# A change to a kernel

A Trainium2 kernel in raw Bass. Each change is traced through the code before it is run; then its result is given, and at the end why.

## The inputs

From the reference program:

~~~python
D_MODEL = 1024
BATCH = 1
SEQ = 256
DEPTH = 2
BLOCK_Q = 128
EPS = 1e-6
NEG = -1e30
D_FF = 2816
MLA_HEADS = 8
MLA_Q_RANK = 256
MLA_KV_RANK = 128
MLA_NOPE = 64
MLA_ROPE = 32
MLA_V = 64
ROPE_THETA = 10000.0
SWA_HEADS = 8
SWA_KV_HEADS = 2
SWA_HD = 64
SWA_WINDOW = 128
NSA_HEADS = 8
NSA_KV_HEADS = 2
NSA_HD = 64
NSA_CMP_LEN = 32
NSA_CMP_STRIDE = 16
NSA_CMP_HIDDEN = 128
NSA_SEL_LEN = 64
NSA_TOPK = 16
NSA_WINDOW = 512
NSA_FORCE = 1e4
DIFF_HEADS = 4
DIFF_HD = 64
N_BUCKETS = 32
MAX_DIST = 128
N_BIAS_HEADS = SWA_HEADS + NSA_HEADS + DIFF_HEADS
N_BRANCH = 4
BRANCH_W = 512
IN_COLS = sum(COL_SIZES)
N_MIXERS = 2
N_ATTN_LAYERS = (DEPTH + 1) // 2
N_RET_LAYERS = DEPTH // 2
NORM_EPS = 1e-6
N_NORMS = 6
DILATED_GROUPS = ((128, 1), (512, 4), (2048, 16))
N_GROUPS = len(DILATED_GROUPS)
H_A = 16
DH_A = 64
D_A = H_A * DH_A
ATTN_IN_COLS = N_GROUPS * 3 * D_A
BLK = 64
NEG_INF = -1e30
NUM_BUCKETS = 32
REL_MAX_DISTANCE = 1024
H_R = 4
DK_R = D_MODEL // H_R
D_V = H_R * DV_R
def setup_inputs(seed=0):
    out = dict(first_inputs(seed))
    for name, value in second_inputs(seed + 1).items():
        if name != "x":
            out[name + "_2"] = value
    return out
def setup_inputs(seed=0):
    import zlib
    import numpy as np
    out = dict(_drawn_inputs(seed))
    spreads = {}
    factors = {'mla_q_norm': 5.474, 'swa_sinks': 3.882}
    for name, (base, spread) in spreads.items():
        noise = np.random.default_rng([zlib.crc32(name.encode()), seed]).standard_normal(out[name].shape)
        drawn = base * np.exp(spread * noise) if base else spread * noise
        out[name] = jnp.asarray(drawn.astype(out[name].dtype))
    for name, factor in factors.items():
        out[name] = (out[name] * factor).astype(out[name].dtype)
    return out
~~~

## The kernel

This version passes the check below. Parts that the changes do not touch are left out, as marked.

~~~python
from contextlib import ExitStack
import math
import numpy as np
import concourse.bass as bass
from concourse import mybir
F32 = mybir.dt.float32
BF16 = mybir.dt.bfloat16
F32R = mybir.dt.float32r
ALU = mybir.AluOpType
ACT = mybir.ActivationFunctionType
AX_X = mybir.AxisListType.X
P = 128
SEQ = 256
TT = SEQ // P
D = 1024
KD = D // P
DEPTH = 2
D_FF = 2816
FT = D_FF // P
EPS = 1e-6
NEG = -1e30
SLOT = 3072
NS = 4
A_COLS = 384
T_PER_SLOT = SLOT // D
MLA_H, NOPE, ROPE, MLA_V = 8, 64, 32, 64
# ... lines 27 to 31 left out
N_BUCKETS, MAX_DIST = 32, 128
# ... lines 33 to 37 left out
T_SQ, T_SK, T_NQ, T_CMP, T_KS, T_KW, T_DQ, T_DK, N_T = 0, 4, 5, 9, 11, 12, 13, 17, 21
# ... lines 39 to 45 left out
C_FFN = FT
C_T = N_T // T_PER_SLOT
C_A = 4
C_WO = 3
T_SLOTS = [4, 5, 7, 8, 10, 12, 13]
S_MLA, S_W1, S_W1_2, S_MERGE_0, S_MERGE_1, S_GATE_0, S_MERGE_3, S_GATE_1, S_BRANCH_2, S_WO = 6, 9, 11, 14, 18, 22, 23, 27, 29, 31
C_MIX = S_WO + C_WO
C_LAYER = 2 * C_FFN + C_MIX
TILE_ORDER = ([T_CMP, T_CMP + 1] + [T_SQ + n for n in range(4)] + [T_SK] + [T_NQ + n for n in range(4)]
              + [T_KS, T_KW] + [T_DQ + n for n in range(4)] + [T_DK + n for n in range(4)])
C_DIL = 3 * 8 + C_WO
C_RET_QK, C_RET_V, C_RET_O = 6, 16, 6
C_RET = C_RET_QK + C_RET_V + C_RET_O
N_SLOTS = DEPTH * C_LAYER + 4 * C_FFN + C_DIL + C_RET
# ... lines 60 to 68 left out
SPLIT_SLOTS = [c for c in range(N_SLOTS) if SLOT_KIND[c] != RAW]
SPLIT_INDEX = {c: k for k, c in enumerate(SPLIT_SLOTS)}
def _bucket_5(dist):
    n = np.maximum(dist, 0)
    half = N_BUCKETS // 2
# ... lines 74 to 76 left out
def _bucket_2(rel):
    half, exact = NB2 // 2, NB2 // 4
# ... lines 79 to 126 left out
def build(nc, stream, x_rows, norm_gT_2, gains_2, table_2, pick_2, ret_const, decay, norm_gT, mla_gT, sinks, posT, lam, subln, table_1, consts, flip_dram, pick_1, out):
    ctx = ExitStack()
    with ctx:
        def sb(name, shape, dt=F32):
            return ctx.enter_context(nc.sbuf_tensor(name, shape, dt))
        def sem(name):
            return ctx.enter_context(nc.semaphore(name))
        ring = sb("ring", [P, NS, SLOT])
        ring_offset = nc.sbuf_base - NS * SLOT * 4
        ring_lo = nc.alloc_sbuf_tensor_at("ring_lo", [P, NS, SLOT], F32R, offset=ring_offset, align_bytes=32)
        ring_hi = sb("ring_hi", [P, 2, SLOT], F32R)
        h = sb("h", [P, TT, D])
        xn = sb("xn", [P, TT, D])
        uT = sb("uT", [P, KD, 2, SEQ], F32R)
        uTh, uTl = uT[:, :, 0, :], uT[:, :, 1, :]
        hid_hi = sb("hid_hi", [P, 2, SEQ], F32R)
        hid_lo = sb("hid_lo", [P, 2, SEQ], F32R)
# ... lines 144 to 151 left out
        norm_g = sb("norm_g", [P, DEPTH, 3, KD])
# ... lines 153 to 159 left out
        h_sq = sb("h_sq", [P, TT])
        r_tok = sb("r_tok", [P, TT])
        y_sq = sb("y_sq", [P, TT, 2])
# ... lines 163 to 169 stand in the diff
        lg = sb("lg", [P, 5, 8])
        stats = sb("stats", [P, 4, 6])
# ... lines 172 to 183 left out
        ident = at["ident"]
# ... lines 185 to 195 left out
        mT_2 = flatY[:, 0:KD * SEQ].rearrange("p (k t) -> p k t", k=KD)
# ... lines 197 to 218 left out
        gain_rows = [gains[:, n, :] for n in range(5)] + [flatY[:, 2048:3072], flatY[:, 3072:4096]]
        flatM = mlaT_all[:, :, :].rearrange("p a b -> p (a b)")
        mT = flatM[:, 0:2048].rearrange("p (k t) -> p k t", k=KD)
# ... lines 222 to 247 left out
        yT_2 = flatM[:, :].rearrange("p (k t) -> p k t", k=16)
# ... lines 249 to 252 left out
        ps = ctx.enter_context(nc.psum_tensor("ps", [P, 8, 512], F32))
        vecs_2 = nc.dram_tensor("bias_vectors_2", (16, NV_2), F32, kind="Internal").ap()
        vecs = nc.dram_tensor("bias_vectors", (21, 512), F32, kind="Internal").ap()
        weights_in = [sem(f"weights_in_{s}") for s in range(NS)]
# ... lines 257 to 267 left out
        dve_chain = sem("dve_chain")
        h_in = sem("h_in")
        part_ready = sem("part_ready")
        h_ready = sem("h_ready")
        final_added = sem("final_added")
# ... lines 273 to 279 stand in the diff
        perm_ready = sem("perm_ready")
        y_squared = sem("y_squared")
        y_mean = sem("y_mean")
        ry_ready = sem("ry_ready")
# ... lines 284 to 296 left out
        hi_ready = sem("hi_ready")
        lo_ready = sem("lo_ready")
# ... lines 299 to 325 left out
        stored_2 = sem("stored_2")
# ... lines 327 to 376 left out
        block = ctx.enter_context(nc.Block())
        H_DMAS = 4
# ... lines 379 to 384 stand in the diff
        MIX_2 = [C_DIL, C_RET]
        HEADS_2 = 16
        NS2 = HEADS_2
        def layer_slot_2(i):
            return C2 + i * (2 * C_FFN + C_DIL)
        PIECES_DIL = 2 * (N_T + TT * C_A + 8 + MLA_H)
        PIECES_RET = PIECES_DIL + 8 * 8
        RET_PIECES = [("qk", t) for t in range(16)]
        for hh in range(RH):
            RET_PIECES += [("row", hh, n) for n in range(8)] + [("turn", hh - 1, n) for n in range(2) if hh]
        RET_PIECES += [("turn", RH - 1, n) for n in range(2)]
        def ret_piece(*what):
# ... lines 397 to 404 stand in the diff
            if n < 6:
                q = qkD[:, b, n, :]
                return (bass.AP(tensor=q.tensor, offset=q.offset + P - 1, ap=[q.ap[0], [P, 2], [-1, P]]),
                        bank[:, 0:SEQ], HD ** -0.5)
            return vD[:, b, n - 6, :], bank[:, 0:A_COLS], n - 6
        def dilated_out(hp):
# ... lines 411 to 417 stand in the diff
            if what[0] == "turn":
                k = 4 * hh + 2 * n
                return yT_2[:, k:k + 2, :].rearrange("p k t -> p (k t)"), bank, None
            a, tt = n // 2, n % 2
            return (None, (hh, a, tt), bank)
# ... lines 423 to 509 left out
        def piece_copied(n):
            mine = sum(ON_ACT[:n + 1])
            return (piece_act_out, mine) if ON_ACT[n] else (piece_dve_out, n + 1 - mine)
# ... lines 513 to 548 left out
        def high(c):
            return ring_hi[:, SPLIT_INDEX[c] % 2, :]
# ... lines 551 to 585 left out
        def done_retention(g, take):
            c0 = layer_slot_2(1) + C_FFN
            end = c0 + C_RET_QK + C_RET_V
            what = RET_PIECES[g - PIECES_RET]
# ... lines 590 to 595 left out
        def _(sp):
# ... lines 597 to 606 left out
            with sp.Fori(1, rounds) as r:
                for s in range(NS):
                    sp.wait_ge(ring_used, r * NS + (s + 1 - NS))
                    load(stream[bass.ds(r * NS + s, 1), :, :].rearrange("o p n -> (o p) n"), s)
            for c in range(rounds * NS, N_SLOTS):
                sp.wait_ge(ring_used, c + 1 - NS)
                load(stream[c, :, :], c % NS)
        @block.tensor
        def _(pe):
            pending = [0]
            def weights(c, i=None):
                v = 16 * (c // NS + 1)
                pe.wait_ge(weights_in[c % NS], v if i is None else 16 * i + v)
            def slot(c):
                return ring[:, c % NS, :]
            def low(c):
                return ring_lo[:, c % NS, :]
            def split_weights(c, i=None):
                v = SPLIT_INDEX[c] + 1
                pe.wait_ge(lo_ready, v if i is None else NS * i + v)
# ... lines 627 to 635 left out
            def mm(out_, lhsT, rhs, start, stop, **kw):
                m = pe.matmul(out_, lhsT, rhs, start=start, stop=stop, **kw)
                if pending[0]:
                    m.then_inc(ring_used, pending[0])
                    pending[0] = 0
                return m
            def norm(p, banks):
                if p == 0:
# ... lines 644 to 650 stand in the diff
                            last = pe.transpose(ps[:, banks[kp], j * SEQ + tt * P:j * SEQ + tt * P + P],
                                                h[:, tt, k * P:(k + 1) * P], ident)
                            if pending[0]:
                                last.then_inc(ring_used, pending[0])
# ... lines 655 to 667 stand in the diff
                            cols, bank = slice(part * D + k * P, part * D + (k + 1) * P), ps[:, 4 + 2 * (t % 2) + part, :]
                            mm(bank, high(c)[:, cols], uT[:, k, :, :].rearrange("p a t -> p (a t)"), k == 0, False,
                               skip_group_check=True)
                            last = mm(bank[:, 0:SEQ], low(c)[:, cols], uTh[:, k, :], False, k == KD - 1,
                                      skip_group_check=True)
                    last.then_inc(gu_ready, 1)
# ... lines 674 to 699 stand in the diff
                        down(c0 + t, t, i)
                gate_up(c0 + FT - 1, FT - 1)
                down(c0 + FT - 2, FT - 2)
                down(c0 + FT - 1, FT - 1, None, True)
            def piece_bank(l, what, n):
                before = piece_before(what, n)
                if before is not None:
                    pe.wait_ge(*piece_copied(piece(l, *before)))
                return ps[:, PIECES[PIECE_INDEX[what, n]][2], :]
            def rows(l, p):
                c0 = mix_slot(l)
                for a in range(C_A):
# ... lines 712 to 715 left out
                    for ks in ((range(5), range(5, KD)) if a < 2 else (range(KD),)):
                        if ks[0] == 5:
                            pe.wait_ge(lo_back, 2 * l + a + 1)
                        for tt in range(TT):
                            for k in ks:
                                if a == 0 and tt == 0:
                                    pe.wait_ge(uT_dve_ready, KD * p + k + 1)
# ... lines 723 to 741 left out
            def tile(l, t):
                c = mix_slot(l) + T_SLOTS[t // T_PER_SLOT]
                split_weights(c)
                bank = piece_bank(l, "tile", t)
# ... lines 746 to 763 left out
            def mla_up(l):
# ... lines 765 to 769 left out
                for n in range(4):
                    bank, tt, half = piece_bank(l, "up", n), n // 2, n % 2
# ... lines 772 to 775 left out
                for n in range(4, 8):
                    bank, tt, half = piece_bank(l, "up", n), (n - 4) // 2, n % 2
# ... lines 778 to 780 left out
            def mla_heads(l, first):
# ... lines 782 to 784 left out
                for n in range(first, first + 4):
                    bank = piece_bank(l, "head", n)
# ... lines 787 to 931 left out
            def merge(l, m):
                b, ct, gate, branch, offset, o = merge_parts(m)
                c, bank = mix_slot(l) + offset, ps[:, 7 - m % 2, :]
                if m < 2:
                    pe.wait_ge(*piece_copied(piece(l, "tile", N_T - 2 + m)))
# ... lines 937 to 946 left out
                if branch:
                    if ct == 0:
                        pe.wait_ge(branch_in, COPIES_LAYER * l + COPIES_OF_BRANCH[b])
                    for k in range(4):
                        last = mm(bank[:, SEQ:2 * SEQ], slot(c)[:, o + k * P:o + (k + 1) * P], yT[b if b < 2 else 3 - b][:, k, :],
                                  k == 0, k == 3)
                last.then_inc(gb_ready, 1)
                if m == N_MERGE - 1 or merge_parts(m + 1)[4] != offset:
                    pending[0] += 1
# ... lines 956 to 985 stand in the diff
                    last = stationary_weights(bank[:, 0:SEQ], c, slice(t * D + k * P, t * D + (k + 1) * P), k,
                                              k == 0, k == KD - 1)
                last.then_inc(piece_ready, 1)
            def row_piece(g, c, tt):
                bank = piece_bank_2(g)
# ... lines 991 to 1002 left out
            def dilated_pieces(c0, hp, ns, p):
                for n in ns:
                    g = PIECES_DIL + 8 * hp + n
                    c = c0 + 3 * hp + (n // 3 if n < 6 else 2)
# ... lines 1007 to 1016 stand in the diff
                        root_row(p, 5)
                    if hp == 0 and n == 3:
                        pe.wait_ge(row_ready, p + 1)
                        for tt in range(TT):
                            last = pe.matmul(ps[:, 4, tt:tt + 1], r_row[0:1, tt * P:(tt + 1) * P], ones[0:1, 0:1],
# ... lines 1022 to 1025 left out
            def dilated_scores(s):
                hp, qt = s // 2, s % 2
                b = hp % 2
                if qt == 0:
                    pe.wait_ge(*piece_copied(PIECES_DIL + 8 * hp + 5))
# ... lines 1031 to 1051 left out
            def dilated_values(s):
                hp, qt = s // 2, s % 2
                b = hp % 2
                if qt == 0:
                    for g in (PIECES_DIL + 8 * hp + 6, PIECES_DIL + 8 * hp + 7):
                        pe.wait_ge(*piece_copied(g))
                    if hp >= 2:
                        pe.wait_ge(stored_2, hp - 1)
# ... lines 1060 to 1066 left out
            def dilated(c0, p):
                dilated_pieces(c0, 0, range(8), p)
                for s in range(NS2 + 1):
# ... lines 1070 to 1073 left out
                    hp = s // 2 + 1
                    if hp < 8:
                        dilated_pieces(c0, hp, range(4 * (s % 2), 4 * (s % 2) + 4), p)
# ... lines 1077 to 1083 stand in the diff
                    for a in range(4):
                        c = c0 + C_RET_QK + 4 * hh + a
                        split_weights(c)
                        for tt in range(TT):
                            row_piece(pc[0], c, tt)
                            pc[0] += 1
                        pending[0] += 1
                def turn(hh):
                    pe.wait_ge(ret_head, hh + 1)
                    for n in range(2):
                        bank = piece_bank_2(pc[0])
# ... lines 1095 to 1100 left out
                        pc[0] += 1
                for t in range(16):
                    c = c0 + t // 3
# ... lines 1104 to 1113 stand in the diff
                    if t % 3 == 2 or t == 15:
                        pending[0] += 1
# ... lines 1116 to 1124 left out
                def inner_values(hh):
                    for n in (6, 7):
                        pe.wait_ge(*piece_copied(ret_piece("row", hh, n)))
                    if hh == RH - 1:
                        for n in range(2):
                            pe.wait_ge(*piece_copied(ret_piece("turn", hh - 1, n)))
                    pe.wait_ge(ret_inner, hh + 1)
                    for d in range(2):
                        for it in range(TT):
                            js = [j for j in range(TT) if (j <= it if d == 0 else j >= it)]
                            for j in js:
                                last = mm(ps[:, ret_banks(hh) + 2 * d + it, :], inner[:, d, j, it * P:(it + 1) * P],
# ... lines 1137 to 1143 stand in the diff
                    if hh:
                        turn(hh - 1)
                    if hh == RH - 1:
                        for n in range(2):
                            pe.wait_ge(*piece_copied(ret_piece("turn", 0, n)))
                        project(range(0, 4))
                    inner_values(hh)
                for n in range(2):
                    pe.wait_ge(*piece_copied(ret_piece("turn", RH - 2, n)))
                project(range(4, 12))
                turn(RH - 1)
                for n in range(2):
                    pe.wait_ge(*piece_copied(ret_piece("turn", RH - 1, n)))
# ... lines 1157 to 1193 left out
        def _(act):
            def take_high(c):
                act.wait_ge(weights_in[c % NS], 16 * (c // NS + 1))
                if SPLIT_INDEX[c] >= 2:
                    act.wait_ge(ring_used, emptied_before(c))
                act.activation(split_part(c, high(c)), split_part(c, ring[:, c % NS, :]), ACT.Copy)\
                    .then_inc(hi_ready, 1)
            def take_high_back(c):
# ... lines 1202 to 1220 stand in the diff
                        return v if i is None else NS * i + v
                    v, c = FT * f + g + 1, c0 + g
                    if i is not None:
# ... lines 1224 to 1226 left out
                    act.activation(high(c)[:, 2 * D:3 * D], ring[:, c % NS, 2 * D:3 * D], ACT.Copy).then_inc(down_hi, 1)
# ... lines 1228 to 1233 left out
                    act.activation(hid_hi[:, g % 2, :], prod[:, g % 2, :], ACT.Copy).then_inc(hid_hi_ready, 1)
                    if c + 2 < N_SLOTS:
                        c += 2
                        w = 16 * (c // NS + 1)
                        act.wait_ge(weights_in[c % NS], w if i is None else 16 * i + w)
                        act.activation(high(c)[:, 0:2 * D], ring[:, c % NS, 0:2 * D], ACT.Copy).then_inc(hi_ready, 1)
# ... lines 1240 to 1246 left out
            def square_outputs(q):
                for n in range(4):
                    act.wait_ge(part_ready, 4 * q + n + 1)
                    act.activation(ps[:, 4 + n, :], ps[:, n, :], ACT.Square, scale=D ** -0.5,
                                   accum_out=y_sq[:, n // 2, n % 2:n % 2 + 1]).then_inc(y_squared, 1)
# ... lines 1252 to 1265 left out
            def dilated(c0):
# ... lines 1267 to 1272 left out
                for s in range(NS2 + 1):
# ... lines 1274 to 1279 left out
                    if s < NS2:
                        for j in range(2):
                            x = small[:, 2 * (s % 2) + j, :]
                            act.wait_ge(max_2_ready, 2 * s + j + 1)
                            act.activation(probs[:, j, :], biased_2[:, j, :], ACT.Exp, bias=x[:, 2:3],
                                           accum_out=x[:, 4:5]).then_inc(exp_2_done, 1)
# ... lines 1286 to 1289 left out
                    hp = s // 2 + 1
# ... lines 1291 to 1378 left out
            def exps(l, t):
# ... lines 1380 to 1382 left out
                for j, u in enumerate(UNITS[2 * t:2 * t + 2]):
# ... lines 1384 to 1387 left out
                    last = act.activation(p[:, P:3 * P], x[:, P:3 * P], ACT.Exp, bias=s[:, 1, j, 1:2],
                                          accum_out=s[:, 2, j, 1:2])
# ... lines 1390 to 1453 left out
            for n in range(4):
                tt, cols = n // 2, slice(512 * (n % 2), 512 * (n % 2) + 512)
                act.wait_ge(final_added, n + 1)
                act.activation(xn[:, tt, cols], h[:, tt, cols], ACT.Square, scale=D ** -0.5,
                               accum_out=y_sq[:, tt, n % 2:n % 2 + 1]).then_inc(y_squared, 1)
            for i in range(DEPTH):
# ... lines 1460 to 1467 left out
                else:
                    act.wait_ge(r_ready, 7 + 3 * i + 1)
# ... lines 1470 to 1477 left out
        def _(dve):
            chain = [0]
            def link(ins):
                chain[0] += 1
                ins.then_inc(dve_chain, 1)
                dve.wait_ge(dve_chain, chain[0])
            def take_low(c):
                dve.wait_ge(hi_ready, SPLIT_INDEX[c] + 1)
                dve.tensor_tensor(split_part(c, ring_lo[:, c % NS, :]), split_part(c, ring[:, c % NS, :]),
                                  split_part(c, high(c).bitcast(F32)), ALU.subtract).then_inc(lo_ready, 1)
            def take_low_back(c):
# ... lines 1489 to 1495 stand in the diff
                    hi = uTh[:, k, :].bitcast(F32)
                    if residues:
                        hi = hi.rearrange("p (r j) -> p j r", r=4)
                    dve.scalar_tensor_tensor(dst, src, gain[:, k:k + 1], hi, ALU.mult,
# ... lines 1500 to 1511 stand in the diff
                dve.wait_ge(row_psum, p + 1)
                src = ps[:, bank, 0:SEQ]
                if residues:
                    dve.tensor_copy(r_row[:, :].rearrange("p (r j) -> p j r", r=4),
                                    src.rearrange("p (j r) -> p j r", r=4)).then_inc(row_ready, 1)
                else:
                    dve.tensor_copy(r_row[:, :], src).then_inc(row_ready, 1)
                dve.wait_ge(row_ready, p + 1)
            def ffn(f, c0, p):
                def tile(g, i=None):
                    def later(v):
                        return v if i is None else NS * i + v
                    v, c = FT * f + g + 1, c0 + g
                    dve.wait_ge(down_hi, later(v))
# ... lines 1526 to 1532 stand in the diff
                    dve.wait_ge(gu_summed, later(v))
                    dve.tensor_tensor(gu[:, g % 2, :, :], gu[:, g % 2, :, :],
                                      r_row[:, :].rearrange("p (a c) -> p a c", a=1).to_broadcast([P, 2, SEQ]),
                                      ALU.mult).then_inc(gu_scaled, 1)
                    dve.wait_ge(silu_ready, later(v))
                    dve.tensor_tensor(prod[:, g % 2, :], sil[:, g % 2, :], gu[:, g % 2, 1, :],
                                      ALU.mult).then_inc(prod_ready, 1)
# ... lines 1540 to 1546 stand in the diff
                                          high(c)[:, 0:2 * D].bitcast(F32), ALU.subtract).then_inc(lo_ready, 1)
                tile(0)
                tile(1)
                with dve.Fori(0, (FT - 6) // NS) as i:
                    for t in range(NS):
                        tile(2 + t, i)
# ... lines 1553 to 1561 stand in the diff
                dve.wait_ge(y_squared, 4 * j + 2 * tt + 2)
                dve.scalar_tensor_tensor(y_sq[:, tt, 0:1], y_sq[:, tt, 0:1], EPS, y_sq[:, tt, 1:2], ALU.add,
                                         ALU.add).then_inc(y_mean, 1)
            def add_normed(q, gain, factor):
# ... lines 1566 to 1580 stand in the diff
                dve.wait_ge(piece_ready, g + 1)
                dst, src, factor = where(g)
                if factor is None:
# ... lines 1584 to 1590 left out
            def dilated(p):
                copy_row(p, 5, True)
                for n in range(8):
                    copy_2(PIECES_DIL + n, dilated_copy)
                    done_dilated(n, take_low)
                    if n == 3:
                        dve.wait_ge(perm_psum, 1)
                        dve.tensor_copy(r_tok[:, :], ps[:, 4, 0:TT]).then_inc(perm_ready, 1)
                later = []
                for s in range(NS2):
                    hp, qt = s // 2, s % 2
# ... lines 1602 to 1718 left out
                copies("turn", RH - 1)
            def final_norm():
# ... lines 1721 to 1731 stand in the diff
                dst, src = place
                dve.wait_ge(piece_ready, piece(l, what, n) + 1)
                dve.tensor_copy(dst, src).then_inc(piece_dve_out, 1)
# ... lines 1735 to 1755 left out
            def lambdas():
# ... lines 1757 to 1761 left out
                for l in range(DEPTH):
                    dve.tensor_reduce(nlam[:, l, 2:4], lam_prod[:, 2 * l:2 * l + 2, :],
                                      AX_X, ALU.add).then_inc(lam_sums, 1)
# ... lines 1765 to 1971 left out
            def attention(l):
# ... lines 1973 to 1977 left out
                def add(i):
# ... lines 1979 to 2005 left out
            def decay_rates():
                dve.wait_ge(decay_exp, 1)
                link(dve.tensor_scalar(lg[:, 2, :], lg[:, 1, :], -1.0, 1.0, ALU.mult, ALU.add))
                dve.tensor_scalar(lg[:, 4, :], lg[:, 2, :], -1.0, 1.0, ALU.mult, ALU.add).then_inc(decay_one_minus, 1)
# ... lines 2010 to 2017 left out
            dve.memset(ones[:, :], 1.0).then_inc(filled, 1)
# ... lines 2019 to 2022 left out
            dve.tensor_copy(vec_sb[0:13, 512:1024], ps[0:13, 2, :]).then_inc(vec_copied, 1)
            for c in range(2):
# ... lines 2025 to 2034 stand in the diff
                    take_low(layer_slot(l + 1) - C_FFN + j)
                add_output(3 * l + 1, 0.5, h_ready)
                if l == DEPTH - 1:
                    dve.memset(flatM[32:33, NV_2:NV_2 + 48], NEG).then_inc(table_2_masked, 1)
                norm(3 * l + 2, norm_g[:, l, 2, :])
                ffn(2 * l + 1, layer_slot(l + 1) - C_FFN, 3 * l + 2)
                add_output(3 * l + 2, 0.5, h_ready if l + 1 < DEPTH else final_added)
# ... lines 2042 to 2051 stand in the diff
                else:
                    retention(10)
                for j in range(2):
# ... lines 2055 to 2060 left out
        def _(pool):
            def inv_root(n_cols, needs, count, signals):
                pool.wait_ge(needs, count)
                pool.tensor_tensor(rsq[:, 0:n_cols], ssq[:, 0:n_cols], half_neg[:, 0:n_cols],
                                   ALU.pow).then_inc(signals, 1)
            def root(p):
                pool.wait_ge(h_mean, p + 1)
                pool.tensor_tensor(r_tok[:, :], h_sq[:, :], half_neg[:, 0:TT], ALU.pow).then_inc(r_ready, 1)
# ... lines 2069 to 2141 left out
                inv_root(4, ret_moments, hh + 1, ret_inv)
            output_roots(5)
            root(11)
            output_roots(6)
            for tt in range(TT):
                pool.wait_ge(h_ready, 4 * 11 + 2 * tt + 2)
                pool.dma_start(out[tt * P:(tt + 1) * P, :], h[:, tt, :]).then_inc(x_stored, 16)
            pool.wait_ge(x_stored, 32)
def lam_init(l):
    return 0.8 - 0.6 * math.exp(-0.3 * l)
def _tiles(w):
    k, n = w.shape
    return w.reshape(k // P, P, n // P, P).transpose(2, 1, 0, 3)
def pack_stream(x):
# ... lines 2156 to 2162 left out
        for part, w in enumerate((wg, wu)):
# ... lines 2164 to 2180 left out
    def row_form(w):
        nonlocal c
        for n in range(0, w.shape[1], A_COLS):
            part = w[:, n:n + A_COLS].reshape(KD, P, -1).transpose(1, 0, 2)
# ... lines 2185 to 2290 left out
~~~

## The check

Each version is built for the chip and then run in the instruction-level simulator with its race detector on. The run must end, and the outputs must be finite and agree with the reference within bounds. A version can fail by a data race, a semaphore race, a deadlock, NaN or inf, wrong values, a read of memory that it has not written, or a refusal by the build. The simulator fills memory that was never written with NaN and refuses most reads of bytes that still belong to an earlier tile.

## Change 1, to the kernel above

~~~diff
--- before.py
+++ after.py
@@ -163,7 +163,6 @@
         r_y = sb("r_y", [P, TT])
         ones = sb("ones", [P, P])
         r_row = sb("r_row", [P, SEQ])
-        diag = sb("diag", [P, TT, P])
         half_neg = sb("half_neg", [P, 8])
         small = sb("small", [P, 4, 14])
         norm_g2 = sb("norm_g2", [P, DEPTH, 3, KD])
@@ -273,7 +272,6 @@
         h_squared = sem("h_squared")
         h_mean = sem("h_mean")
         r_ready = sem("r_ready")
-        diag_ready = sem("diag_ready")
         row_psum = sem("row_psum")
         row_ready = sem("row_ready")
         perm_psum = sem("perm_psum")
@@ -379,6 +377,8 @@
         PARAM_DMAS = 6
         def layer_slot(l):
             return l * C_LAYER
+        def bank_order(q):
+            return (0, 2, 1, 3) if q < 5 else (0, 1, 2, 3)
         def mix_slot(l):
             return l * C_LAYER + C_FFN
         C2 = DEPTH * C_LAYER
@@ -397,8 +397,14 @@
             return PIECES_RET + RET_PIECES.index(what)
         def ret_banks(hh):
             return 1 if hh + 1 < RH else 4
+        def piece_psum_2(g):
+            n = g - (PIECES_DIL if g < PIECES_RET else PIECES_RET)
+            return ps[:, n - 2 if n in (2, 3) else 6 + g % 2, :]
+        def piece_before_2(g):
+            n = g - (PIECES_DIL if g < PIECES_RET else PIECES_RET)
+            return None if n < 4 else g - 4 if n < 6 else g - 2
         def dilated_copy(g):
-            n, bank = (g - PIECES_DIL) % 8, ps[:, 6 + g % 2, :]
+            n, bank = (g - PIECES_DIL) % 8, piece_psum_2(g)
             b = ((g - PIECES_DIL) // 8) % 2
             if n < 6 and n % 2:
                 return qkD[:, b, n, :], bank[:, 0:SEQ], 1.0
@@ -411,7 +417,7 @@
             return (mT_2[:, hp, :].rearrange("p (j r) -> p r j", r=4),
                     ps[:, 4 + hp % 2, 0:SEQ].rearrange("p (r j) -> p r j", r=4))
         def retention_copy(g):
-            what, bank = RET_PIECES[g - PIECES_RET], ps[:, 6 + g % 2, :]
+            what, bank = RET_PIECES[g - PIECES_RET], piece_psum_2(g)
             if what[0] == "qk":
                 return qkT[:, what[1], :], bank[:, 0:SEQ], 1.0
             hh, n = what[1:]
@@ -644,7 +650,7 @@
                     pe.wait_ge(h_in, 16 * H_DMAS)
                 for kp in range(KD // 2):
                     if p:
-                        pe.wait_ge(h_ready, 4 * p - (kp < 2))
+                        pe.wait_ge(h_ready, 4 * p - 2 * (kp < 2))
                     for j in range(2):
                         for tt in range(TT):
                             k = 2 * kp + j
@@ -655,13 +661,17 @@
                                 pending[0] = 0
                     last.then_inc(xT_ready, 1)
             def root_row(p, bank):
-                pe.wait_ge(diag_ready, p + 1)
-                pe.matmul(ps[:, bank, 0:SEQ], ones[:, :], diag[:, :, :].rearrange("p t c -> p (t c)"),
-                          start=True, stop=True).then_inc(row_psum, 1)
+                pe.wait_ge(r_ready, p + 1)
+                for tt in range(TT):
+                    last = pe.matmul(ps[:, bank, tt * P:(tt + 1) * P], r_tok[:, tt:tt + 1].to_broadcast([P, P]), ident,
+                                     start=True, stop=True)
+                last.then_inc(row_psum, 1)
             def ffn(f, c0, p, last_of_all=False):
                 def gate_up(c, t, i=None, first=False):
                     split_weights(c, i)
                     for part in range(2):
+                        if part and t == 1:
+                            pe.wait_ge(row_ready, p + 1)
                         for k in range(KD):
                             if first and part == 0:
                                 pe.wait_ge(uT_dve_ready, KD * p + k + 1)
@@ -674,26 +684,24 @@
                 def down(c, t, i=None, final=False):
                     v = FT * f + (c - c0) + 1
                     pe.wait_ge(hidden_ready, v if i is None else NS * i + v)
-                    for tt in range(TT):
-                        for half in range(2):
-                            cols = slice(2 * D + half * 512, 2 * D + half * 512 + 512)
-                            x_hi, x_lo = (x[:, t % 2, tt * P:(tt + 1) * P] for x in (hid_hi, hid_lo))
-                            for x, w in ((x_hi, high(c)), (x_hi, low(c)), (x_lo, high(c))):
-                                last = pe.matmul(ps[:, tt * 2 + half, :], x, w[:, cols], start=False,
-                                                 stop=final and x is x_lo, skip_group_check=True)
-                            if final:
-                                last.then_inc(part_ready, 1)
+                    for n in bank_order(p) if final else range(4):
+                        tt, half = n // 2, n % 2
+                        cols = slice(2 * D + half * 512, 2 * D + half * 512 + 512)
+                        x_hi, x_lo = (x[:, t % 2, tt * P:(tt + 1) * P] for x in (hid_hi, hid_lo))
+                        for x, w in ((x_hi, high(c)), (x_hi, low(c)), (x_lo, high(c))):
+                            last = pe.matmul(ps[:, n, :], x, w[:, cols], start=False,
+                                             stop=final and x is x_lo, skip_group_check=True)
+                        if final:
+                            last.then_inc(part_ready, 1)
                     if not final:
                         last.then_inc(ring_used, 1)
                     elif not last_of_all:
                         pending[0] += 1
                 gate_up(c0, 0, first=True)
-                root_row(p, 3)
                 for b in range(4):
-                    if b == 3:
-                        pe.wait_ge(row_ready, p + 1)
                     pe.matmul(ps[:, b, :], zero_bf[:, :], zero_bf[:, 0:1].to_broadcast([1, 512]),
                               start=True, stop=False, skip_group_check=True)
+                root_row(p, 7)
                 with pe.Fori(0, FT // NS) as i:
                     for t in range(NS):
                         gate_up(c0 + t + 1, t + 1, i)
@@ -956,30 +964,30 @@
             def finish_merge(l):
                 for m in range(32, N_MERGE):
                     merge(l, m)
-                out_project(mix_slot(l) + S_WO, lambda k, tt: mT[:, k, tt * P:(tt + 1) * P], KD,
+                out_project(mix_slot(l) + S_WO, lambda k, tt: mT[:, k, tt * P:(tt + 1) * P], KD, 3 * l + 1,
                             (merged, 32 * l + branches_before(32) + 1))
-            def out_project(c0, lhs, nk, blocks=None, ks=None):
+            def out_project(c0, lhs, nk, q, blocks=None, ks=None):
                 for k in range(nk) if ks is None else ks:
                     c = c0 + k // 3
                     weights(c)
                     if blocks is not None:
                         pe.wait_ge(blocks[0], blocks[1] + k)
-                    for tt in range(TT):
-                        for half in range(2):
-                            cols = slice((k % 3) * D + half * 512, (k % 3) * D + half * 512 + 512)
-                            if k == nk - 1:
-                                pe.matmul(ps[:, tt * 2 + half, :], lhs(k, tt), slot(c)[:, cols],
-                                          start=False, stop=True).then_inc(part_ready, 1)
-                            else:
-                                mm(ps[:, tt * 2 + half, :], lhs(k, tt), slot(c)[:, cols], k == 0, False)
+                    for n in bank_order(q) if k == nk - 1 else range(4):
+                        tt, half = n // 2, n % 2
+                        cols = slice((k % 3) * D + half * 512, (k % 3) * D + half * 512 + 512)
+                        if k == nk - 1:
+                            pe.matmul(ps[:, n, :], lhs(k, tt), slot(c)[:, cols],
+                                      start=False, stop=True).then_inc(part_ready, 1)
+                        else:
+                            mm(ps[:, n, :], lhs(k, tt), slot(c)[:, cols], k == 0, False)
                     if k % 3 == 2 or k == nk - 1:
                         pending[0] += 1
             def piece_bank_2(g):
-                s, v = piece_copied(g - 2)
-                pe.wait_ge(s, v)
-                return ps[:, 6 + g % 2, :]
-            def tile_piece(g, c, t, needs=None, bank=None):
-                bank = piece_bank_2(g) if bank is None else bank
+                if piece_before_2(g) is not None:
+                    pe.wait_ge(*piece_copied(piece_before_2(g)))
+                return piece_psum_2(g)
+            def tile_piece(g, c, t, needs=None):
+                bank = piece_bank_2(g)
                 for k in range(KD):
                     if needs is not None:
                         pe.wait_ge(uT_dve_ready, needs + k + 1)
@@ -1007,10 +1015,8 @@
                     split_weights(c)
                     if hp == 0 and n in (2, 5):
                         pe.wait_ge(lo_back, 2 * DEPTH + n // 3 + 1)
-                    if hp == 0 and n < 2:
-                        tile_piece(g, c, n, KD * p if n == 0 else None, ps[:, 6 + g % 2, :])
-                    elif n < 6:
-                        tile_piece(g, c, n % 3)
+                    if n < 6:
+                        tile_piece(g, c, n % 3, KD * p if hp == 0 and n == 0 else None)
                     else:
                         row_piece(g, c, n - 6)
                     if hp == 0 and n == 1:
@@ -1077,7 +1083,7 @@
                     if s:
                         dilated_values(s - 1)
                 pe.wait_ge(pT_2_ready, 2 * NS2)
-                out_project(c0 + 24, lambda k, tt: mT_2[:, k, tt * P:(tt + 1) * P], KD, (stored_2, 1))
+                out_project(c0 + 24, lambda k, tt: mT_2[:, k, tt * P:(tt + 1) * P], KD, p, (stored_2, 1))
             def retention(c0, p):
                 pc = [PIECES_RET]
                 def rows_of(hh):
@@ -1104,10 +1110,7 @@
                     split_weights(c)
                     if t in (2, 5):
                         pe.wait_ge(lo_back, 2 * DEPTH + 2 + t // 3 + 1)
-                    if t < 2:
-                        tile_piece(pc[0], c, t, KD * p if t == 0 else None, ps[:, 6 + pc[0] % 2, :])
-                    else:
-                        tile_piece(pc[0], c, t % 3)
+                    tile_piece(pc[0], c, t % 3, KD * p if t == 0 else None)
                     if t == 1:
                         root_row(p, 5)
                     pc[0] += 1
@@ -1137,7 +1140,7 @@
                                           vH[hh % 2][:, j, :], j == js[0], j == js[-1])
                     last.then_inc(ret_y, 1)
                 def project(ks):
-                    out_project(c0 + C_RET_QK + C_RET_V, lambda k, tt: yT_2[:, k, tt * P:(tt + 1) * P], 16, None, ks)
+                    out_project(c0 + C_RET_QK + C_RET_V, lambda k, tt: yT_2[:, k, tt * P:(tt + 1) * P], 16, p, None, ks)
                 for hh in range(RH):
                     inner_scores(hh)
                     rows_of(hh)
@@ -1202,19 +1205,13 @@
                 act.wait_ge(ring_used, emptied_before(c))
                 act.activation(high(c)[:, 2 * D:], ring[:, c % NS, 2 * D:], ACT.Copy).then_inc(hi_back, 1)
             def norm(p, gain, residues=False):
-                def square(tt):
-                    if p:
-                        act.wait_ge(h_ready, 4 * p - 2 + 2 * tt)
-                    act.activation(xn[:, tt, :], h[:, tt, :], ACT.Square,
-                                   accum_out=h_sq[:, tt:tt + 1]).then_inc(h_squared, 1)
                 if p == 0:
                     act.wait_ge(h_in, 16 * H_DMAS)
-                square(0)
                 for k in range(KD):
                     act.wait_ge(xT_ready, 4 * p + k // 2 + 1)
                     dst, src = turned_places(uTh, k, turned_psum(p, k), residues)
                     act.activation(dst, src, ACT.Copy, scale=gain[:, k:k + 1]).then_inc(uT_act_ready, 1)
-                square(1)
+                act.activation(xn[:, 0, :], h[:, 0, :], ACT.Square, accum_out=h_sq[:, 0:1]).then_inc(h_squared, 1)
             def ffn(f, c0):
                 def tile(g, i=None):
                     def later(v):
@@ -1489,7 +1486,11 @@
                 dve.wait_ge(hi_back, BACK_SLOTS.index(c) + 1)
                 dve.tensor_tensor(ring_lo[:, c % NS, 2 * D:], ring[:, c % NS, 2 * D:],
                                   high(c)[:, 2 * D:].bitcast(F32), ALU.subtract).then_inc(lo_back, 1)
-            def norm(p, gain, residues=False, backs=()):
+            def take_low_late(c):
+                dve.wait_ge(hi_ready, SPLIT_INDEX[c] + 1)
+                dve.tensor_tensor(ring_lo[:, c % NS, 0:2 * D], ring[:, c % NS, 0:2 * D],
+                                  high(c)[:, 0:2 * D].bitcast(F32), ALU.subtract).then_inc(lo_ready, 1)
+            def norm(p, gain, residues=False, late=None, backs=()):
                 for k in range(KD):
                     dve.wait_ge(uT_act_ready, KD * p + (k // 2) * 2 + 2)
                     dst, src = turned_places(uTl, k, turned_psum(p, k), residues)
@@ -1500,12 +1501,12 @@
                                              ALU.subtract).then_inc(uT_dve_ready, 1)
                 for c in backs[:1]:
                     take_low_back(c)
-                dve.wait_ge(h_squared, 2 * (p + 1))
+                link(dve.tensor_tensor_reduce(xn[:, 1, :], h[:, 1, :], h[:, 1, :], 1.0, 0.0, ALU.mult, ALU.add,
+                                              accum_out=h_sq[:, 1:2]))
+                dve.wait_ge(h_squared, p + 1)
                 dve.tensor_scalar(h_sq[:, :], h_sq[:, :], 1.0 / D, EPS, ALU.mult, ALU.add).then_inc(h_mean, 1)
-                dve.wait_ge(r_ready, p + 1)
-                for tt in range(TT):
-                    last = dve.tensor_scalar(diag[:, tt, :], ident, r_tok[:, tt:tt + 1], None, ALU.mult)
-                last.then_inc(diag_ready, 1)
+                if late is not None:
+                    take_low_late(late)
                 for c in backs[1:]:
                     take_low_back(c)
             def copy_row(p, bank, residues=False):
@@ -1526,7 +1527,7 @@
                     dve.tensor_tensor(ring_lo[:, c % NS, 2 * D:3 * D], ring[:, c % NS, 2 * D:3 * D],
                                       high(c)[:, 2 * D:3 * D].bitcast(F32), ALU.subtract)
                     if i is None and g == 0:
-                        copy_row(p, 3)
+                        copy_row(p, 7)
                     dve.wait_ge(gu_halved, later(v))
                     dve.tensor_tensor(gu[:, g % 2, :, :], ps[:, 4 + 2 * (g % 2):6 + 2 * (g % 2), 0:SEQ],
                                       gu_low, ALU.add).then_inc(gu_summed, 1)
@@ -1540,7 +1541,7 @@
                     dve.wait_ge(hid_hi_ready, later(v))
                     dve.tensor_tensor(hid_lo[:, g % 2, :], prod[:, g % 2, :], hid_hi[:, g % 2, :].bitcast(F32),
                                       ALU.subtract).then_inc(hidden_ready, 1)
-                    if c + 2 < N_SLOTS:
+                    if g < FT - 1 and c + 2 < N_SLOTS:
                         c += 2
                         dve.wait_ge(hi_ready, later(SPLIT_INDEX[c] + 1))
                         dve.tensor_tensor(ring_lo[:, c % NS, 0:2 * D], ring[:, c % NS, 0:2 * D],
@@ -1553,9 +1554,9 @@
                 for g in range(FT - 4, FT):
                     tile(g)
             def add_output(q, factor, signals):
-                for n in range(4):
+                for i, n in enumerate(bank_order(q)):
                     tt, cols = n // 2, slice(512 * (n % 2), 512 * (n % 2) + 512)
-                    dve.wait_ge(part_ready, 4 * q + n + 1)
+                    dve.wait_ge(part_ready, 4 * q + i + 1)
                     dve.scalar_tensor_tensor(h[:, tt, cols], ps[:, n, :], factor, h[:, tt, cols],
                                              ALU.mult, ALU.add).then_inc(signals, 1)
             def mean_of_output(j, tt):
@@ -1566,15 +1567,20 @@
                 j = q - 5
                 for n in range(4):
                     tt, cols = n // 2, slice(512 * (n % 2), 512 * (n % 2) + 512)
-                    dve.wait_ge(y_squared, 4 * j + n + 1)
-                    dve.scalar_tensor_tensor(xn[:, tt, cols], ps[:, n, :], factor, gain[:, cols], ALU.mult, ALU.mult)
                     if n % 2:
                         mean_of_output(j, tt)
-                for tt in range(TT):
+                    else:
+                        dve.wait_ge(y_squared, 4 * j + n + 1)
+                    last = dve.scalar_tensor_tensor(xn[:, tt, cols], ps[:, n, :], factor, gain[:, cols], ALU.mult, ALU.mult)
+                chain[0] += 1
+                last.then_inc(dve_chain, 1)
+                for n in (0, 2, 1, 3) if q < 11 else (0, 1, 2, 3):
+                    tt, cols = n // 2, slice(512 * (n % 2), 512 * (n % 2) + 512)
                     dve.wait_ge(ry_ready, 2 * j + tt + 1)
-                    for cols in (slice(0, 512), slice(512, 1024)):
-                        dve.scalar_tensor_tensor(h[:, tt, cols], xn[:, tt, cols], r_y[:, tt:tt + 1], h[:, tt, cols],
-                                                 ALU.mult, ALU.add).then_inc(h_ready, 1)
+                    if n == 3:
+                        dve.wait_ge(dve_chain, chain[0])
+                    dve.scalar_tensor_tensor(h[:, tt, cols], xn[:, tt, cols], r_y[:, tt:tt + 1], h[:, tt, cols],
+                                             ALU.mult, ALU.add).then_inc(h_ready, 1)
             def copy_2(g, where):
                 if ON_ACT[g]:
                     return
@@ -1721,11 +1727,11 @@
                 for tt in range(TT):
                     mean_of_output(0, tt)
                 dve.wait_ge(gains_in, 16 * 8)
-                for tt in range(TT):
+                for n in (0, 2, 1, 3):
+                    tt, cols = n // 2, slice(512 * (n % 2), 512 * (n % 2) + 512)
                     dve.wait_ge(ry_ready, tt + 1)
-                    for cols in (slice(0, 512), slice(512, 1024)):
-                        dve.scalar_tensor_tensor(h[:, tt, cols], h[:, tt, cols], r_y[:, tt:tt + 1],
-                                                 gain_rows[0][:, cols], ALU.mult, ALU.mult).then_inc(h_ready, 1)
+                    dve.scalar_tensor_tensor(h[:, tt, cols], h[:, tt, cols], r_y[:, tt:tt + 1],
+                                             gain_rows[0][:, cols], ALU.mult, ALU.mult).then_inc(h_ready, 1)
                 dve.wait_ge(vec_2_ready, 1)
                 dve.tensor_copy(vec_2_sb, ps[:, 1, :]).then_inc(vec_2_copied, 1)
             def copy_piece(l, what, n, place):
@@ -2025,10 +2031,10 @@
                 take_low(c)
             for l in range(DEPTH):
                 c = layer_slot(l) + C_FFN
-                norm(3 * l, norm_g[:, l, 0, :])
+                norm(3 * l, norm_g[:, l, 0, :], late=layer_slot(l) + 1 if l else None)
                 ffn(2 * l, layer_slot(l), 3 * l)
                 add_output(3 * l, 0.5, h_ready)
-                norm(3 * l + 1, norm_g[:, l, 1, :], backs=(c, c + 1))
+                norm(3 * l + 1, norm_g[:, l, 1, :], late=c + 1, backs=(c, c + 1))
                 projections(l)
                 attention(l)
                 for j in range(2):
@@ -2042,10 +2048,10 @@
             final_norm()
             for i in range(DEPTH):
                 c = layer_slot_2(i) + C_FFN
-                norm(6 + 3 * i, norm_g2[:, i, 0, :])
+                norm(6 + 3 * i, norm_g2[:, i, 0, :], late=layer_slot_2(i) + 1)
                 ffn(4 + 2 * i, layer_slot_2(i), 6 + 3 * i)
                 add_normed(6 + 3 * i, gain_rows[1 + 3 * i], 0.5)
-                norm(7 + 3 * i, norm_g2[:, i, 1, :], i == 0, (c, c + 1))
+                norm(7 + 3 * i, norm_g2[:, i, 1, :], i == 0, c + 1, (c, c + 1))
                 if i == 0:
                     dilated(7)
                     decay_rates()
~~~

### Trace

1. The hunks, in order.
- `diag` and `diag_ready` go, and `bank_order` is added.
- `piece_psum_2` and `piece_before_2` put pieces 2 and 3 in banks 0 and 1. Both copy helpers follow.
- PE `norm` waits for `h_ready` at `4 * p - 2 * (kp < 2)`.
- `root_row` multiplies broadcast `r_tok` by `ident`. The FFN row moves from bank 3 to bank 7, with a `row_ready` wait in `gate_up`.
- `down` and `out_project` finish banks in `bank_order`.
- ACT squares only `h[:, 0, :]`, and DVE squares `h[:, 1, :]` by `tensor_tensor_reduce`. The DVE `r_ready` wait goes.
- `take_low_late` replaces the low-part split at g = 21.
- `add_output`, `add_normed` and `final_norm` are reordered.

2. Is the root row still right? `out = lhsT.T @ rhs` gives out[m, n] = sum over k of r_tok[k] * ident[k, n] = r_tok[n], equal on every row, as the old ones-times-diagonal gave. Each half has `start=True`. The second start clears bits of the bank but not data, and nothing accumulates, so both halves stand. The SBUF operands and PSUM output suit PE.

3. Who writes `r_tok` before PE reads it? Pool does, under `r_ready`, and PE waits for p + 1. Can the next Pool write overtake PE? It needs the next `h_mean`, which DVE issues after `copy_row` has met `row_psum` p + 1. For p = 7, DVE overwrites `r_tok` only after `perm_psum`, which follows `row_ready`. Both are ordered. ACT reads of `r_tok` in `projections` are left out and stay unjudged.

4. Bank 7 in the FFN. `gate_up(c0, 0)` uses banks 4 and 5 and has waited for every `uT_dve_ready`, so turned data in bank 7 is consumed. The row then lands in bank 7. t = 1 uses bank 6 for part 0 and bank 7 for part 1, and the latter sits behind `pe.wait_ge(row_ready, p + 1)`. DVE reaches `copy_row(p, 7)` in tile 0, which does not need `gate_up` 1, so no cycle appears. Banks 0 to 3 no longer hold the row, so dropping the b == 3 wait exposes nothing.

5. `h_ready` counts. For p = 1, q = 0 adds banks 0, 2, 1, 3. At 4 - 2 = 2, banks 0 and 2 are done, which are columns 0 to 511 of both token tiles and serve k = 0 to 3. `final_norm` takes the count from 20 to 24 in the same order, so p = 6 waits for 22 and then 24. q = 6 to 10 also use 0, 2, 1, 3. For q = 11 the order is natural and the output DMA waits for 46 and 48, matching two tiles of two halves.

6. `part_ready` counts. PE and `add_output` both use `bank_order(q)` with index i. From q = 5 the order is natural, so `square_outputs` at `4 * q + n + 1` and `final_added` at n + 1 still name the right bank.

7. Squares. ACT writes `xn[:, 0, :]` after all four `xT_ready` steps, the last behind `h_ready` 4p. DVE's read of `h[:, 1, :]` follows `uT_act_ready` for k = 7, hence the same count. `link` covers the accumulator before `tensor_scalar`, and `h_squared` p + 1 matches one ACT increment per norm. For p = 7 to 11, `xn[:, 1, :]` was last read by DVE before `h_ready` 4p.

8. The late split. At g = 21 the skipped slot is c0 + 23. The next norms pass `c + 1` = c0 + 22 + 1, `layer_slot(1) + 1` and `layer_slot_2(i) + 1`, which are the same slots. The first norm passes none, as nothing precedes it. ACT still raises `hi_ready` for those slots, and `h_mean` is issued before the late wait, so `r_ready` is not held by it. `lo_ready` stays in slot order.

9. Pieces. Pieces 0 and 1 use banks 6 and 7, 2 and 3 use banks 0 and 1, 4 and 5 wait for g - 4, and 6 onward for g - 2. Each reused bank waits for its own previous piece. Banks 0 and 1 were drained by the add before `h_ready` 4p, and again by the `uT_dve_ready` steps that piece 0 waits for. Later score banks are partly left out and are not judged.

10. `add_normed` on DVE. Call the `xn` writes X0 to X3, the means M0 and M1, and the final updates H0 to H3. The new order is X0, M0, X1, X2, M1, X3, with `dve_chain` raised by X3. Formerly X1 stood before M0. For q below 11 the reads go H0, H2, H1, H3. H0 waits for `ry_ready` 2j + 1, which Pool raises after M0, so X0 is complete. H2 waits for 2j + 2, after M1, which covers X1 and X2, and so also covers H1. H3 waits for the chain.

11. Does q = 11 keep that cover? j = 6 and the order is H0, H1, H2, H3. H0 and H1 both wait for `ry_ready` 2 * 6 + 1 = 13, whose natural source is M0. X1 is issued after M0. H1 reads `xn[:, 0, 512:1024]`, exactly X1's bytes. X2 and M1 wait for `y_squared` from ACT, which says nothing of X1. The chain wait runs only for `n == 3`. The next `ry_ready` 14 comes at H2, after H1. No printed wait joins X1's completion to H1.

12. Does the DVE queue close it? The Trainium skill's VectorE page says the DRAIN does not make a same-engine read-after-write safe and a semaphore is needed, though one intervening op removed the stale read in measurement. X2, M1, X3 and H0 intervene, so the values are probably right. The kernel itself waits on its own semaphores for such reads (`link`, `row_ready`), which fits a detector that demands an explicit order. The Pool body of `output_roots` is left out. Only if its first root waited for both means would the gap be covered, and the per-tile counts in `mean_of_output` speak against that.

13. Weighing. Counts, banks and the late split close. The open place is H1 of the last `add_normed`, a same-engine read after write of `xn` that no semaphore orders. It does not depend on data. The forecast is a data race reported there, with the detector's treatment of same-queue reads as the main doubt.

Verdict before the run: it fails with a data race (chance of passing: 27 in 100).

### Result

The version failed with a data race.

~~~text
RaceCondition: Single-core race (core 0)
READ(xn) without proper synchronization with prior op WRITE(xn) which is DVE instruction #2750, but this READ is only synchronized with DVE instructions through #2749.
Prior Instruction I-18110 : DVE TensorScalarPtr out=[dt.float32@xn_set+512:[[2048, 128], [1, 512]]] in=[dt.float32@ps_set+512:[[4096, 128], [1, 512]], 0.5, dt.float32@yR_set+3584:[[4096, 128], [1, 512]]] op0=AluOpType.mult reverse0=False op1=AluOpType.mult reverse1=False apply_transpose=False is_tensor_scalar_addr=False is_scalar_tensor_tensor=True is_tensor_tensor_scan=False negate_second_output=False 
Current Instruction I-18119 : DVE TensorScalarPtr wait:S[ry_ready]>=13 out=[dt.float32@h_set+512:[[2048, 128], [1, 512]]] in=[dt.float32@xn_set+512:[[2048, 128], [1, 512]], dt.float32@r_y_set:[[2, 128], [1, 1]], dt.float32@h_set+512:[[2048, 128], [1, 512]]] op0=AluOpType.mult reverse0=False op1=AluOpType.add reverse1=False apply_transpose=False is_tensor_scalar_addr=False is_scalar_tensor_tensor=True is_tensor_tensor_scan=False negate_second_output=False  update:S[h_ready]++1
~~~

## Trying a fix

Step 11 found it: the reader I-18119, with `ry_ready` >= 13, is H1 at q = 11; the writer I-18110, DVE #2750, is X1. Coverage ends at #2749. H1 needs the wait on `dve_chain`, which X3 raises after X1; the guard `if n == 3:` withholds it.

~~~diff
--- before.py
+++ after.py
@@ -1578,5 +1578,5 @@
                     tt, cols = n // 2, slice(512 * (n % 2), 512 * (n % 2) + 512)
                     dve.wait_ge(ry_ready, 2 * j + tt + 1)
-                    if n == 3:
+                    if n % 2:
                         dve.wait_ge(dve_chain, chain[0])
                     dve.scalar_tensor_tensor(h[:, tt, cols], xn[:, tt, cols], r_y[:, tt:tt + 1], h[:, tt, cols],
~~~

At q = 11 H1 now waits for X3's increment, issued after X1 and before H0 in the same queue, so X1 is covered and no cycle arises. For q below 11 the wait merely comes before H1, which was covered already. No increment is added, so the counts of `dve_chain` stay right. The remaining risk is another race that this stop hid, late in the program or in left-out lines. Chance of passing: 88 in 100.

The patched version passed the check.

The run confirms that the wait on `dve_chain` before H1 covers X1's write; the patched version was not run on a chip. The patch cures the fault. H1 now waits for X3 in every call, although q below 11 was covered already, and the wait at n = 3 is then redundant. No part of the change is lost. The printed lines show no other place to mend.

## Why change 1 failed

The rule, from the message, is that a same-engine read needs a wait or an explicit drain that covers the write. Before the change the odd half was written first and the mean taken after it, so the mean's signal covered both halves. The Trainium skill's VectorE page also asks for a semaphore, but one intervening DVE op removed the stale read in its measurement; four stand here, so likely only the checker objects.

The trace in hindsight. The forecast was right, and step 11 decided it. Steps 3 and 9 left `projections` and the later score banks unjudged. Step 12 left the body of `output_roots` open; the message settles it, since 13 synchronizes DVE only through #2749. It also settles that the checker counts a same-queue read with four instructions in between as unordered. The patched version keeps the order of the last call and the output waits that step 5 counted.

To carry over. When a signalling instruction is moved ahead of a write on the same engine, recheck every later reader that relied on that signal, in each order a conditional loop can take, here the special order of the last call.
